# A change to a kernel

A Trainium2 kernel in raw Bass. Each change is traced through the code before it is run; then its result is given, and at the end why.

## The inputs

From the reference program:

~~~python
D_MODEL = 1024
BATCH = 1
SEQ = 128
DEPTH = 1
DEC_BATCH = 1
DEC_SEQ = 2048
PAST_LEN = 256
GRID_W = 64
MIX_WIDTH = D_MODEL
POOL_WINDOWS = (2, 4, 8, 16)
POOL_WIDTH = MIX_WIDTH // 4
POOL_GROUP = POOL_WIDTH // len(POOL_WINDOWS)
ATTN_WIDTH = MIX_WIDTH - POOL_WIDTH
N_HEADS = 6
HEAD_DIM = ATTN_WIDTH // (2 * N_HEADS)
V_DIM = 2 * HEAD_DIM
IN_WIDTH = POOL_WIDTH + 3 * ATTN_WIDTH
N_EXPERTS = 16
CAPACITY_FACTOR = 2
D_EXPERT = D_MODEL
ROPE_BASE = 10000.0
EPS = 1e-6
Q_BLOCK = 128
kernel_name = "hybrid_pool_diffattn_ec_moe_diffusion_step"
_drawn_inputs = setup_inputs
def setup_inputs(seed: int = 0) -> dict:
    key = jax.random.key(seed)
    ks = jax.random.split(key, 32)
    f32 = jnp.float32
    nrm = lambda k, shape, s: jax.random.normal(k, shape, f32) * s
    D = D_MODEL
    return {
        "x_prompt": nrm(ks[0], (BATCH, SEQ, D), 1.0),
        "x_sample": nrm(ks[1], (DEC_BATCH, DEC_SEQ, D), 1.0),
        "cache_k": nrm(ks[2], (DEC_BATCH, DEPTH, PAST_LEN, N_HEADS, 2, HEAD_DIM), 1.0),
        "cache_v": nrm(ks[3], (DEC_BATCH, DEPTH, PAST_LEN, N_HEADS, V_DIM), 1.0),
        "c": nrm(ks[4], (DEC_BATCH, D), 1.0),
        "c_ctx": nrm(ks[5], (D,), 1.0),
        "norm1_g": 1.0 + nrm(ks[6], (DEPTH, D), 0.02),
        "norm2_g": 1.0 + nrm(ks[7], (DEPTH, D), 0.02),
        "w_ada": nrm(ks[8], (DEPTH, D, 6 * D), 0.5 * D ** -0.5),
        "b_ada": nrm(ks[9], (DEPTH, 6 * D), 0.02),
        "w_in": nrm(ks[10], (DEPTH, D, IN_WIDTH), D ** -0.5),
        "q_norm_g": 1.0 + nrm(ks[11], (DEPTH, HEAD_DIM), 0.02),
        "k_norm_g": 1.0 + nrm(ks[12], (DEPTH, HEAD_DIM), 0.02),
        "lambda_q1": nrm(ks[13], (DEPTH, HEAD_DIM), 0.1),
        "lambda_k1": nrm(ks[14], (DEPTH, HEAD_DIM), 0.1),
        "lambda_q2": nrm(ks[15], (DEPTH, HEAD_DIM), 0.1),
        "lambda_k2": nrm(ks[16], (DEPTH, HEAD_DIM), 0.1),
        "subln_g": 1.0 + nrm(ks[17], (DEPTH, V_DIM), 0.02),
        "w_pool": nrm(ks[18], (DEPTH, len(POOL_WINDOWS), POOL_GROUP, POOL_GROUP), POOL_GROUP ** -0.5),
        "pool_scale": 1.0 + nrm(ks[19], (DEPTH, POOL_WIDTH), 0.1),
        "w_out": nrm(ks[20], (DEPTH, MIX_WIDTH, D), MIX_WIDTH ** -0.5),
        "w_router": nrm(ks[21], (DEPTH, D, N_EXPERTS), D ** -0.5),
        "w_gate": nrm(ks[22], (DEPTH, N_EXPERTS, D, D_EXPERT), D ** -0.5),
        "w_up": nrm(ks[23], (DEPTH, N_EXPERTS, D, D_EXPERT), D ** -0.5),
        "w_down": nrm(ks[24], (DEPTH, N_EXPERTS, D_EXPERT, D), D_EXPERT ** -0.5),
    }
def setup_inputs(seed=0):
    import zlib
    import numpy as np
    out = dict(_drawn_inputs(seed))
    spreads = {}
    factors = {'cache_k': 6.348,
     'cache_v': 5.296,
     'norm1_g': 2.875,
     'norm2_g': 8.0,
     'q_norm_g': 8.0,
     'k_norm_g': 3.16,
     'lambda_q1': 8.0,
     'lambda_k1': 8.0,
     'lambda_q2': 8.0,
     'lambda_k2': 8.0,
     'subln_g': 8.0,
     'pool_scale': 4.328}
    for name, (base, spread) in spreads.items():
        noise = np.random.default_rng([zlib.crc32(name.encode()), seed]).standard_normal(out[name].shape)
        drawn = base * np.exp(spread * noise) if base else spread * noise
        out[name] = __import__('jax').numpy.asarray(drawn.astype(out[name].dtype))
    for name, factor in factors.items():
        out[name] = (out[name] * factor).astype(out[name].dtype)
    return out
~~~

## The kernel

This version passes the check below. Parts that the changes do not touch are left out, as marked.

~~~python
from contextlib import ExitStack
import numpy as np
import concourse.bass as bass
from concourse import mybir
F32 = mybir.dt.float32
F32R = mybir.dt.float32r
BF16 = mybir.dt.bfloat16
U32 = mybir.dt.uint32
ALU = mybir.AluOpType
ACT = mybir.ActivationFunctionType
AX = mybir.AxisListType.X
P = 128
D = 1024
KD = D // P
T = 2048
TP = 128
NS = T // P
NT = NS + 1
PAST = 256
NPAST = PAST // P
H = 6
# ... lines 22 to 30 left out
CAPP = 2 * TP // NE
SLOTS = CAPP + CAP
PAD = 8
MODS = 6 * D
# ... lines 35 to 45 left out
class Slot:
    def __init__(self, h, i, j=None, odd=0, first=None):
        self.h, self.j, self.odd, self.first = h, j, odd, first
        self.i = i if j is None else first + 2 * j + odd
        ref = i if j is None else first + odd
        self.par = ref % 2
        self.prev_par = 1 - self.par if ref else 0
        self.zero = j is None and i == 0
        self.front, self.back, self.qkv, self.kq = kinds(h, ref)
def kinds(h, i):
    front = None if h < 1 or h > H else ("prompt" if i == NS else "sample")
    if i:
        back = None if h < 1 or h > H else "sample"
    else:
        back = "prompt" if h >= 2 else None
    return front, back, h < H, (h < H if i else 1 <= h <= H)
def previous(s):
    if s.j is not None:
        return Slot(s.h, None, s.j, s.odd - 1, s.first)
# ... lines 65 to 70 stand in the diff
    def __init__(self, sem, per, par=None, sync=None):
        self.sem, self.par, self.sync = sem, par, sync
        self.per, self.start, total = {}, {}, 0
        for step in all_steps():
            n = per(*step, *kinds(*step))
            if par is not None and step[1] % 2 != par:
# ... lines 77 to 86 left out
    def wait(self, eng, s, k=0):
        value = self.before(s) + k
        if isinstance(value, int):
            if value > 0:
                eng.wait_ge(self.sem, value)
        else:
            assert self.start[(s.h, s.first + s.odd)] + k > 0
            eng.wait_ge(self.sem, value)
            if self.sync and eng is self.sync[0]:
                eng.sem_inc(self.sync[1], 1)
PIECES_FROM, PIECES = 3, 12
PIECE = KD * 3 * P // PIECES
def run_steps(eng, h, body):
    first = PIECES_FROM + (2 if h <= 1 else 0)
# ... lines 101 to 107 left out
def stage_heads(nc, g, io, outs, held):
    GROUPS = ((0, 1024), (1024, KEYS))
    BLOCKS = KEYS // P
    TGROUPS = [[0, 1]] + [list(range(b, b + 4)) for b in range(2, BLOCKS, 4)]
    ACT_COPIES = 4
    W3 = 3 * P
    sems = []
    with ExitStack() as ctx:
# ... lines 116 to 124 left out
        def event(name, per, par=None):
# ... lines 126 to 133 left out
        w_lent = lent("w_lent", 4 * KD * W3)
# ... lines 135 to 157 left out
        on = sb("on", [P, P])
# ... lines 159 to 180 left out
        scT = sb("scT", [P, KD, 2])
# ... lines 182 to 200 left out
        mod = w_lent[0:2, other + 4096:other + 6144]
        rows_p = w_lent[:, other + 4096:other + 6144].rearrange("p (v d) -> p v d", v=2)
        rows_s = v[:].rearrange("p a b c -> p (a b c)")[:, BLOCKS * P:BLOCKS * P + 2 * D].rearrange("p (v d) -> p v d", v=2)
# ... lines 204 to 206 left out
        w_blk = ep
        p_tok = kTp_lent.rearrange("p (a n) -> p a n", a=2)
        picker = vp[0:2]
# ... lines 210 to 216 stand in the diff
        qT_dram = nc.dram_tensor("qT_d", (2, NS, P, 4 * P), F32).ap()
        def on_front(n_s, n_p):
            return lambda h, i, front, back, qkv, kq: {"sample": n_s, "prompt": n_p, None: 0}[front]
        def on_back(n_s, n_p):
            return lambda h, i, front, back, qkv, kq: {"sample": n_s, "prompt": n_p, None: 0}[back]
# ... lines 222 to 232 left out
        o_done, o_sq_done, oms_done, orr_done, on_done, oT_ready, o_hi, o_lo = (
# ... lines 234 to 239 left out
        ada2_done, mod2_done = (event(n, lambda h, i, f, b, qkv, kq: 1 if h == H and i < NS else 0)
                                for n in ("ada2_done", "mod2_done"))
        mod2_in, mod2_saved = sem("mod2_in"), sem("mod2_saved")
# ... lines 243 to 271 left out
        def groups_of(kind):
            return GROUPS if kind == "sample" else ((0, P),)
# ... lines 274 to 295 left out
        def _(sp):
# ... lines 297 to 333 left out
            def load_past(h):
# ... lines 335 to 343 left out
                sp.dma_start(v[:, h % 2, 0:NPAST, :],
                             io["cache_v"][0, 0].rearrange("(t p) h d -> p t h d", p=P)[:, :, h, :]).then_inc(past_in, 16)
            def save_out(s):
                o_lo.wait(sp, s, 1)
                tile, head = (s.i - 1, s.h - 1) if s.back == "sample" else (NS, s.h - 2)
                sp.dma_start(g.cat[bass.ds(tile, 1), :, 2 + head].rearrange("o p l c -> (o p) l c"),
                             cat[:, s.par].bitcast(F32)).then_inc(cat_saved[s.par].sem, 16)
# ... lines 351 to 357 left out
            def load_x(t):
                if t >= 4:
                    sp.wait_ge(xT_ready, 2 * (t - 3))
                src = io["x_sample"][0, t * P:t * P + P, :] if t < NS else io["x_prompt"][0]
                sp.dma_start(xt[:, t % 4, :], src).then_inc(x_in[t % 4], 16)
            def load_trig(t):
                if t >= 2:
                    sp.wait_ge(tab_made, 2 * (t - 1))
                sp.dma_start(trig[:, t % 2], io["rope_tables"][:, :, t, :]).then_inc(trig_in[t % 2], 16)
# ... lines 367 to 379 left out
            with nc.allow_non_contiguous_dma(reason="1024 small constants"):
                sp.dma_start(c_raw[:, 0, :], io["c"].rearrange("b (k p) -> p (b k)", p=P)).then_inc(c_in, 16)
                sp.dma_start(c_raw[:, 1, :], io["c_ctx"].rearrange("(k p) -> p k", p=P)).then_inc(c_in, 16)
            sp.dma_start(mod, io["b_ada"][0, 0:2 * D].partition_broadcast(2)).then_inc(b_in, 16)
            sp.dma_start(g1row, io["norm1_g"][0].partition_broadcast(2)).then_inc(g1_in, 16)
# ... lines 385 to 387 left out
            sp.dma_start(wp_raw, io["w_in"][0].rearrange("(k p) n -> p k n", p=P)[:, :, 0:POOL]).then_inc(wp_in, 16)
# ... lines 389 to 391 left out
            for n, name in enumerate(("lambda_q1", "lambda_k1", "lambda_q2", "lambda_k2")):
                sp.dma_start(parts[:, n, 0, :], io[name][0].partition_broadcast(P)).then_inc(lam_loaded, 16)
            with nc.allow_non_contiguous_dma(reason="128 small constants"):
                sp.dma_start(sg_raw[:], io["subln_g"][0].rearrange("(p o) -> p o", o=1)).then_inc(lam_loaded, 16)
            sp.dma_start(inv_w[:], io["pool_inv_width"]).then_inc(small_in, 16)
            sp.dma_start(edge[:], io["pool_edge"]).then_inc(small_in, 16)
            with nc.allow_non_contiguous_dma(reason="256 small constants"):
                sp.dma_start(pscale[:], io["pool_scale"][0].rearrange("(k p) -> p k", p=P)).then_inc(small_in, 16)
            for n, name in enumerate(("q_norm_g", "k_norm_g")):
                sp.dma_start(gains[:, 0, n, :], io[name][0].partition_broadcast(P)).then_inc(gains_in, 16)
                halves = io[name][0].rearrange("(a b c) -> a b c", a=2, b=2)
                for b in range(2):
                    dst = gains[:, 1, n, :].rearrange("p (a b c) -> p a b c", a=2, b=2)[:, :, b, :]
                    sp.dma_start(dst, halves[:, 1 - b, :].partition_broadcast(P)).then_inc(gains_in, 16)
            load_x(3)
            sp.wait_ge(blk_zero, 1)
            for n in range(4):
                r = 64 * (n % 2)
                sp.dma_start(w_blk[r:r + 64, n // 2, r:r + 64], io["w_pool"][0, n]).then_inc(blk_in, 16)
# ... lines 411 to 414 left out
            def first_pass(s):
# ... lines 416 to 432 left out
                if t == NS:
                    load_rows(Slot(1, 0), s)
# ... lines 435 to 441 stand in the diff
                if s.zero and s.h < H:
                    load_past(s.h)
                if s.h == 1 and s.zero:
                    for n in range(6, 10):
                        save_pooled(n)
                if s.j is not None:
                    t = Slot(s.h, None, s.j, s.odd + 1, s.first)
                else:
                    t = Slot(s.h, s.i + 1) if s.i < NS else Slot(s.h + 1, 0)
                p = previous(s)
                loads(t, s)
                if t.h == H and t.i < NS if t.j is None else t.h == H:
# ... lines 454 to 460 stand in the diff
                if s.zero and s.kq:
                    rot_done.wait(sp, s, 1)
# ... lines 463 to 468 left out
                if t.qkv and not t.zero:
                    cos_done.wait(sp, s, 1 if s.kq else 0)
                    sin_done.wait(sp, s, 2 if s.kq else 0)
                    load_tab(t)
            for t in range(NT):
# ... lines 474 to 482 stand in the diff
                sp.wait_ge(ev.sem, ev.total)
            sp.wait_ge(ctx_saved, 32 * H)
        def act_copies(s):
            return {"sample": ACT_COPIES, "prompt": 1, None: 0}[s.back]
        def dve_copies(s):
            return 5 - ACT_COPIES if s.back == "sample" else 0
# ... lines 489 to 491 left out
        def _(pe):
            def scores(s, c):
# ... lines 494 to 504 left out
                for n, (lo, hi) in enumerate(groups_of(s.front)):
# ... lines 506 to 511 left out
                    stationary = qT[:, s.par] if s.front == "sample" else qTp[:, head % 2]
                    at = lo if s.front == "sample" else 1024 * c
                    parts_of = [(lo, min(lo + 1024, hi)), (min(lo + 1024, hi), hi)]
# ... lines 515 to 521 stand in the diff
                            for x in range(first, last, 512):
                                y = min(x + 512, last)
                                keys = kT[:, head % 2, c, x:y] if s.front == "sample" else kTp[:, head % 2, c, :]
                                mm = nc.tensor.matmul(ps_s[:, at + x - lo:at + y - lo], lhs, keys, start=(half == 0),
                                                      stop=(half == 1))
                    mm.then_inc(s_ready.sem, 1)
            def turn(s, n):
                blocks = TGROUPS[n] if s.back == "sample" else [0]
                src = e[:, s.prev_par, 0] if s.back == "sample" else ep[:, 0]
# ... lines 531 to 541 stand in the diff
            def weighted(s, n):
                head = s.h - 1 if s.back == "sample" else s.h - 2
                blocks = TGROUPS[n] if s.back == "sample" else [0]
                if n < ACT_COPIES:
                    aT_act.wait(pe, s, n + 1)
                else:
                    aT_dve.wait(pe, s, n - ACT_COPIES + 1)
# ... lines 549 to 555 stand in the diff
                    last = BLOCKS - 1 if s.back == "sample" else 0
                    mm = nc.tensor.matmul(ps_m[:, 0:P], aT[:, n % 2, m * P:m * P + P], vals, start=(b == 0),
                                          stop=(b == last))
                mm.then_inc(pv_part.sem, 1)
            def attention_back(s):
                if s.back == "prompt":
# ... lines 562 to 571 left out
            def project(s, ks):
                if ks[0] == 0:
# ... lines 574 to 585 left out
                    o_done.wait(pe, s, 1 if s.back else 0)
# ... lines 587 to 592 left out
            def turn_past(s, turned):
# ... lines 594 to 596 left out
                o_lo.wait(pe, s)
# ... lines 598 to 605 left out
            def turn_kq(s):
# ... lines 607 to 609 left out
                o_lo.wait(pe, s)
# ... lines 611 to 628 left out
            def turn_out(s):
                on_done.wait(pe, s, 1)
                aT_dve.wait(pe, s, dve_copies(s))
                aT_act.wait(pe, s, act_copies(s))
                nc.tensor.transpose(ps_t[:, 0, 2 * P:3 * P], on[:], g.ident[:]).then_inc(oT_ready.sem, 1)
# ... lines 634 to 639 left out
            def spread_rows(j):
                for half in range(2):
                    src = (g1row, mod)[j][:, half * 512:half * 512 + 512]
# ... lines 643 to 645 left out
            def spread_prompt(n):
                j, half = 1 - n // 2, n % 2
                src = (g1row, mod)[j][:, half * 512:half * 512 + 512]
                if n:
                    pe.wait_ge(rows_p_copied, n)
                nc.tensor.matmul(ps_m[:], picker[:, 1, :], src, start=True, stop=True).then_inc(rows_p_ready, 1)
# ... lines 652 to 681 left out
            def mix_pool(n):
# ... lines 683 to 687 left out
                elif n >= 6 and n % 2:
                    kq_copied.wait(pe, Slot(1, 0))
# ... lines 690 to 695 left out
                src = pooled[:, fc, :] if q < 4 else pooled_p[:, fc, :]
                nc.tensor.matmul(mixed_at(n)[:, 0:nt * P], w_blk[:, fc, :], src, start=True, stop=True).then_inc(mix_ready, 1)
            def first_pass(s):
# ... lines 699 to 709 left out
                if s.kq:
                    turn_kq(s)
                else:
# ... lines 713 to 727 stand in the diff
                if s.front:
                    scores(s, 0)
                if s.back:
                    attention_back(s)
                if s.h == 1 and s.zero:
                    for n in (8, 9):
                        mix_pool(n)
                    pe.wait_ge(catp_hi, 10)
# ... lines 736 to 742 stand in the diff
                if s.j is None and s.i == 2 and s.h < H:
                    turn_past(s, s)
                if s.kq:
                    turn_kq(s)
                elif s.back:
                    turn_out(s)
# ... lines 749 to 758 left out
            spread_rows(0)
            turn_rows(0)
            for t in range(NT):
# ... lines 762 to 768 stand in the diff
                aT_ready.wait(act, s, n + 1)
                if s.h == 1 and s.j is None and s.i == 1 and n == 0:
                    act.wait_ge(cat_a_saved, 16 * cat_a_uses(10))
                    act.wait_ge(cat_b_saved, 32)
                pv_part.wait(act, s, max(n - 1, 0))
                w_ = len(TGROUPS[n]) * P if s.back == "sample" else P
                nc.scalar.copy(aT[:, n % 2, 0:w_], ps_t[:, n % 2, 0:w_]).then_inc(aT_act.sem, 1)
            def exps(s, c):
                negm_done.wait(act, s, c + 1)
                aT_ready.wait(act, s, 0)
                coef_done.wait(act, s, 0)
                for n, (lo, hi) in enumerate(groups_of(s.front)):
                    if s.front == "sample":
                        out, src, acc = e[:, s.par, c, lo:hi], ps_s[:, lo:hi], l3[:, s.par, c, n:n + 1]
                    else:
                        out, src, acc = ep[:, c, :], ps_s[:, 1024 * c:1024 * c + P], l3p[:, c, 0:1]
                    nc.scalar.activation(out, src, ACT.Exp, bias=negm[:, s.par, c:c + 1], scale=HD ** -0.5,
                                         accum_out=acc).then_inc(exp_done.sem, 1)
            def squares_kq(s):
                qk_copied.wait(act, s)
                ms_done.wait(act, s)
                for j in range(4):
                    nc.scalar.activation(qk2[:, j, :], qk[:, j, :], ACT.Square,
                                         accum_out=sq4[:, j:j + 1]).then_inc(sq_done.sem, 1)
# ... lines 793 to 798 stand in the diff
                nc.scalar.activation(o_sq[:], o[:], ACT.Square, accum_out=oss[:]).then_inc(o_sq_done.sem, 1)
            def split_kq(s):
                rot_done.wait(act, s, 1)
                kq_ready.wait(act, s)
                nc.scalar.copy(parts[:, :, 0, :].bitcast(F32R), rot[:]).then_inc(hi_done.sem, 1)
                nc.scalar.copy(parts[:, 0:2, 2, :].bitcast(F32R), rot[:, 0:2, :]).then_inc(hi_done.sem, 1)
            def split_past(s):
# ... lines 806 to 808 left out
                nc.scalar.copy(past_parts[:, :, :, 0, :].bitcast(F32R), past[:]).then_inc(past_hi, 1)
            def copy_projected(s):
# ... lines 811 to 813 left out
                nc.scalar.copy(qk[:].rearrange("p j d -> p (j d)"), projected(s)[:, 0:2 * P]).then_inc(qk_copied.sem, 1)
                if s.j is None and s.i == NS:
                    dst = vp[:, s.h % 2, :]
# ... lines 817 to 819 left out
                else:
                    dst = v[:, s.h % 2, bass.ds(NPAST + s.i, 1), :].rearrange("p o c -> p (o c)")
                nc.scalar.copy(dst, projected(s)[:, 2 * P:3 * P]).then_inc(v_copied.sem, 1)
            def split_piece(s):
                act.wait_ge(w_in, 48 * (s.h + 2))
                qkv_ready.wait(act, Slot(s.h, 1))
# ... lines 826 to 833 left out
            def copy_spread(j):
                act.wait_ge(rows_ready, 2 - j)
                for half in range(2):
                    src = (ps_s[:, half * 512:half * 512 + 512], ps_t[:, half, :])[j]
                    nc.scalar.copy(rows_s[:, j, half * 512:half * 512 + 512], src).then_inc(rows_copied, 1)
            def copy_prompt(n):
                j, half = 1 - n // 2, n % 2
                act.wait_ge(rows_p_ready, n + 1)
                nc.scalar.copy(rows_p[:, j, half * 512:half * 512 + 512], ps_m[:]).then_inc(rows_p_copied, 1)
            def high_rows(t):
                if t >= 2:
                    act.wait_ge(hT_saved[t % 2], 16 * (t // 2))
                    qkv_ready.wait(act, Slot(0, t - 1))
# ... lines 847 to 851 left out
            def copy_pool(t):
# ... lines 853 to 855 left out
                nc.scalar.copy(p_tok[:, t % 2, :], ps_s[:, 2048:2048 + POOL]).then_inc(p_copied, 1)
# ... lines 857 to 866 left out
            def split_rest(h):
                act.wait_ge(w_in, 48 * (h + 1))
                for n in range(PIECES):
                    sl = slice(PIECE * n, PIECE * n + PIECE)
                    nc.scalar.copy(flat(w[:, h % 2, 0])[:, sl], w_raw[:].rearrange("p k c n -> p (k c n)")[:, sl]).then_inc(w_hi, 1)
            def first_pass(s):
# ... lines 873 to 882 left out
                copy_pool(s.i)
                if s.i + 3 < NT:
                    square_rows(s.i + 3)
# ... lines 886 to 892 stand in the diff
                    for n in range(act_copies(s)):
                        copy_turned(s, n)
                if s.h == 1 and s.zero:
# ... lines 896 to 900 left out
                if s.front:
                    exps(s, 0)
                if s.back:
                    square_out(s)
                if s.kq:
                    split_kq(s)
                if s.j is None and s.i == 2 and s.h < H:
# ... lines 908 to 913 stand in the diff
                    copy_projected(s)
            act.wait_ge(c_packed, 1)
            nc.scalar.activation(scT[:], cT[:], ACT.Silu).then_inc(c_silu, 1)
# ... lines 917 to 919 left out
            nc.scalar.copy(wp[:, 0], wp_raw).then_inc(wp_hi, 1)
# ... lines 921 to 926 left out
            act.wait_ge(lam_step, 6)
            square_rows(2)
            for t in range(NT):
# ... lines 930 to 936 stand in the diff
                ms_done.wait(pool, s, 1)
                qkn_done.wait(pool, s)
                nc.gpsimd.tensor_tensor(r4[:], ms4[:], g.nhalf[:, 0:4], ALU.pow).then_inc(r4_done.sem, 1)
            def rotate(s):
# ... lines 941 to 958 left out
                if not s.zero and s.h:
                    pool.wait_ge(ctx_saved, 32 * s.h)
                nc.gpsimd.tensor_tensor(rot[:], cosp[:], sinp[:], ALU.add).then_inc(rot_done.sem, 1)
            def low_kq(s):
                hi_done.wait(pool, s, 1)
                rot_done.wait(pool, s, 1)
# ... lines 965 to 970 stand in the diff
            def first_pass(s):
                if s.kq:
# ... lines 973 to 976 left out
                    rsqrt_rows(s.i + 3)
            def body(s):
# ... lines 979 to 984 stand in the diff
                    nc.gpsimd.tensor_tensor(orr[:], oms[:], g.nhalf[:, 0:1], ALU.pow).then_inc(orr_done.sem, 1)
                if s.kq:
                    low_kq(s)
# ... lines 988 to 1005 left out
        def _(dve):
            def coefficient(s):
                exp_done.wait(dve, s)
                sums = l3[:, s.prev_par] if s.back == "sample" else l3p[:, :, 0:1]
                o_done.wait(dve, s)
                nc.vector.tensor_reduce(l[:], sums, AX, ALU.add).then_inc(l_sum.sem, 1)
                l_sum.wait(dve, s, 1)
                nc.vector.reciprocal(rl[:], l[:]).then_inc(l_rec.sem, 1)
                l_rec.wait(dve, s, 1)
                mixed.wait(dve, s)
                nc.vector.scalar_tensor_tensor(coef[:], l[:, 0:1], rl[:, 1:2], neglam[:], ALU.mult,
                                               ALU.mult).then_inc(coef_done.sem, 1)
                coef_done.wait(dve, s, 1)
            def mix(s, n):
                if s.back == "sample":
                    lo, hi = TGROUPS[n][0] * P, (TGROUPS[n][-1] + 1) * P
                    a, b = e[:, s.prev_par, 0, lo:hi], e[:, s.prev_par, 1, lo:hi]
                else:
                    a, b = ep[:, 0, :], ep[:, 1, :]
                nc.vector.scalar_tensor_tensor(a, b, coef[:], a, ALU.mult, ALU.add).then_inc(mixed.sem, 1)
            def maximum(s, c, n):
                lo, hi = groups_of(s.front)[n]
                at = lo if s.front == "sample" else 1024 * c
                per = len(groups_of(s.front))
                s_ready.wait(dve, s, per * c + n + 1)
                nc.vector.tensor_reduce(mx[:, c, n:n + 1], ps_s[:, at:at + hi - lo], AX, ALU.max).then_inc(mx_part.sem, 1)
            def negate(s, c):
                per = len(groups_of(s.front))
                mx_part.wait(dve, s, per * (c + 1))
                nc.vector.tensor_reduce(mxc[:, c:c + 1], mx[:, c, 0:per], AX, ALU.max).then_inc(mx_all.sem, 1)
                mx_all.wait(dve, s, c + 1)
                exp_done.wait(dve, s)
                nc.vector.tensor_scalar(negm[:, s.par, c:c + 1], mxc[:, c:c + 1], -HD ** -0.5, None,
                                        ALU.mult).then_inc(negm_done.sem, 1)
            def copy_turned(s, n):
                aT_ready.wait(dve, s, n + 1)
                pv_part.wait(dve, s, n - 1)
                w_ = len(TGROUPS[n]) * P
                nc.vector.tensor_copy(aT[:, n % 2, 0:w_], ps_t[:, n % 2, 0:w_]).then_inc(aT_dve.sem, 1)
# ... lines 1045 to 1074 left out
            def evacuate(s):
                pv_part.wait(dve, s, 5 if s.back == "sample" else 1)
                on_done.wait(dve, s)
                o_sq_done.wait(dve, s)
                nc.vector.tensor_scalar(o[:], ps_m[:, 0:P], rl[:, 0:1], None, ALU.mult).then_inc(o_done.sem, 1)
            def mean_square(s):
                o_sq_done.wait(dve, s, 1)
                orr_done.wait(dve, s)
                nc.vector.tensor_scalar(oms[:], oss[:], 1.0 / P, EPS, ALU.mult, ALU.add).then_inc(oms_done.sem, 1)
            def normal_out(s):
                orr_done.wait(dve, s, 1)
                oT_ready.wait(dve, s)
                nc.vector.tensor_scalar(on[:], o[:], orr[:], None, ALU.mult).then_inc(on_done.sem, 1)
            def split_out(s):
                oT_ready.wait(dve, s, 1)
                kq_ready.wait(dve, s, 2 if s.kq else 0)
                cat_saved[s.par].wait(dve, s, 0)
                turned = ps_t[:, 0, 2 * P:3 * P]
                nc.vector.tensor_scalar(cat[:, s.par, 0, :], turned, sg[:], None, ALU.mult).then_inc(o_hi.sem, 1)
                o_hi.wait(dve, s, 1)
                nc.vector.scalar_tensor_tensor(cat[:, s.par, 1, :], turned, sg[:],
                                               cat[:, s.par, 0, :].bitcast(F32), ALU.mult,
                                               ALU.subtract).then_inc(o_lo.sem, 1)
# ... lines 1098 to 1106 left out
            def scale_rows(t):
                rows = rows_s if t < NS else rows_p
# ... lines 1109 to 1123 left out
            def make_tab(s):
# ... lines 1125 to 1132 left out
                for n in range(2):
                    ins = nc.vector.tensor_tensor(
# ... lines 1135 to 1137 left out
                    ins.then_inc(tab_made, 1)
            def copy_pT(s):
# ... lines 1140 to 1143 left out
                dst = pT[:, :, PAD + s.i * P:PAD + s.i * P + P] if s.i < NS else pTp[:, :, PAD:PAD + TP]
                nc.vector.tensor_copy(dst, ps_t[:, 0, 2 * P:4 * P].rearrange("p (f n) -> p f n", f=2)).then_inc(pT_copied, 1)
            made = [0]
            def linked(ins):
                made[0] += 1
                ins.then_inc(chain, 1)
                dve.wait_ge(chain, made[0])
            def pool_sums(n):
# ... lines 1152 to 1154 left out
                src, out = (pT[:, fc, 512 * q:512 * q + e_], pooled) if q < 4 else (pTp[:, fc, :], pooled_p)
# ... lines 1156 to 1191 left out
            def first_pass(s):
# ... lines 1193 to 1208 left out
                make_tab(s)
                if t == 2:
                    past_low(s)
# ... lines 1212 to 1218 stand in the diff
                if s.back == "sample":
                    mix(s, 1)
                if s.h == 1 and s.zero:
# ... lines 1222 to 1250 left out
                if s.front:
                    for n in range(1, len(groups_of(s.front))):
                        maximum(s, 1, n)
                    negate(s, 1)
                if s.back:
                    normal_out(s)
                if s.j is None and s.i == 2 and s.h < H:
                    past_low(s)
                if s.kq:
# ... lines 1260 to 1275 stand in the diff
            for b in range(2):
                ins = nc.vector.tensor_copy(picker[:, b, :], g.ident[0:2, b:b + 1].broadcast_to([2, P]))
            ins.then_inc(picked, 1)
# ... lines 1279 to 1282 left out
            nc.vector.scalar_tensor_tensor(g1row, mod[:, D:2 * D], 1.0, g1row, ALU.add, ALU.mult).then_inc(a_row, 1)
# ... lines 1284 to 1296 left out
            nc.vector.tensor_reduce(lam2[:], lam_prod, AX, ALU.add).then_inc(lam_step, 1)
# ... lines 1298 to 1300 left out
            nc.vector.tensor_scalar(neglam[:], neglam[:], -LAMBDA_INIT, None, ALU.add).then_inc(lam_step, 1)
            nc.vector.tensor_scalar(sg[:], sg_raw[:], 1.0 - LAMBDA_INIT, None, ALU.mult).then_inc(lam_step, 1)
            dve.wait_ge(lam_step, 6)
            means(2)
            for t in range(NT):
# ... lines 1306 to 1312 stand in the diff
def stage_output(nc, g, io, outs, held):
    LOOP_FROM, LOOP_PAIRS = 3, 6
    sems = []
    with ExitStack() as ctx:
# ... lines 1317 to 1323 left out
        rows = sb("mod_rows", [P, 2, 3, D])
# ... lines 1325 to 1341 left out
        ps_t = ctx.enter_context(nc.psum_tensor("o_ps_t", [P, 2, 512], F32))
# ... lines 1343 to 1366 left out
        def _(sp):
# ... lines 1368 to 1373 left out
            def load(t, par, prompt, before):
# ... lines 1375 to 1378 left out
                src = io["x_prompt"][0] if prompt else io["x_sample"][0].rearrange("(t p) d -> t p d", p=P)[
                    tile_of(t)].rearrange("o p d -> (o p) d")
                sp.dma_start(xt[:, par, :], src).then_inc(x_in[par], 16)
            def store(t, par, prompt, before):
                hold(x1_done, t + 1)
                dst = outs["y_prompt"][0] if prompt else outs["y_sample"][0].rearrange("(t p) d -> t p d", p=P)[
                    tile_of(t)].rearrange("o p d -> (o p) d")
                sp.dma_start(dst, x1[:, par, :]).then_inc(x1_saved[par], 16)
# ... lines 1387 to 1389 left out
            def body(t, par, prompt, before):
                if isinstance(t, int):
                    if t + 1 < NT:
                        load(t + 1, 1 - par, int(t + 1 == NS), (t + 1) // 2)
                else:
                    load(t + 1, 1 - par, 0, None)
                store(t, par, prompt, before)
            for k in range(KD):
                sp.dma_start(w_raw[:, k, :], io["w_out"][0, k * P:k * P + P, :]).then_inc(wraw_in[k], 16)
                if k == 0:
                    load(0, 0, 0, 0)
            for b in range(2):
                for n, at in enumerate((2, 3, 4)):
                    sp.dma_start(rows[:, b, n, :], g.mod[b, at * D:at * D + D].partition_broadcast(P)).then_inc(rows_in, 16)
# ... lines 1404 to 1410 left out
        def _(pe):
            def turn(t, par):
                wait_positive(pe, h2_done, t + 1)
                wait_positive(pe, h2T_done, 2 * t)
                for half in range(2):
                    for k in range(4 * half, 4 * half + 4):
                        mm = nc.tensor.transpose(ps_t[:, half, (k % 4) * P:(k % 4) * P + P], h2[:, par, k * P:k * P + P],
                                                 g.ident[:])
                    mm.then_inc(h2T_ready, 1)
# ... lines 1420 to 1450 left out
        def _(dve):
# ... lines 1452 to 1460 left out
            def softmax(t):
# ... lines 1462 to 1469 left out
                dst = g.aff[:, bass.ds(t, 1), :].rearrange("p o e -> p (o e)")
# ... lines 1471 to 1510 left out
            def body(t, par, prompt, before):
                if not (isinstance(t, int) and t == 0):
                    copies(t - 1)
                    exponentials(t - 1)
                wait_positive(act, x1_done, t + 1)
                wait_positive(act, ss_done, t)
                wait_positive(act, ms_done, t)
                nc.scalar.activation(junk[:], x1[:, par, :], ACT.Square, accum_out=ss[:, par:par + 1]).then_inc(ss_done, 1)
# ... lines 1519 to 1523 left out
            def body(t, par, prompt, before):
                wait_positive(pool, ms_done, t + 1)
                wait_positive(pool, scaled, t - 1)
                nc.gpsimd.tensor_tensor(rinv[:, par:par + 1], ms[:, par:par + 1], g.nhalf[:, 0:1],
                                        ALU.pow).then_inc(rinv_done, 1)
            clear_spent(pool, spent)
            run_tiles(pool, body)
def stage_select(nc, g, held):
    ROUNDS, STEPS = 10, 8
    sems = []
    with ExitStack() as ctx:
# ... lines 1535 to 1547 left out
        same = sb("same", [P, P], BF16)
# ... lines 1549 to 1564 left out
        ps_rp = ctx.enter_context(nc.psum_tensor("ps_rp", [P, 512], F32))
        ps_w = ctx.enter_context(nc.psum_tensor("ps_w", [P, 4, 512], F32))
# ... lines 1567 to 1596 left out
        def _(dve):
# ... lines 1598 to 1606 left out
            for n in range(2):
                rows = slice(8 * n, 8 * n + 8 + n)
                src = g.aff[:, rows, :].rearrange("p t (o e) -> p t o e", o=1)
# ... lines 1610 to 1680 left out
        def _(act):
            for n in (0, 2, 4):
                act.wait_ge(turned, n + 1)
                src = ps_w[:, n, :] if n < 4 else ps_rp[:, 0:P]
                nc.scalar.copy(affT[:, 512 * n:min(512 * n + 512, NT * P)], src).then_inc(turned_s, 1)
        @block.tensor
        def _(pe):
# ... lines 1688 to 1692 left out
            def turn(n):
                pe.wait_ge(spread, n // 2 + 1 if n < 4 else 2)
                for t in range(4 * n, min(4 * n + 4, NT)):
                    at = (t % 4) * P
                    mm = nc.tensor.transpose(ps_w[:, n, at:at + P] if n < 4 else ps_rp[:, 0:P],
                                             wide[:, t].rearrange("p k e -> p (k e)"), g.ident[:])
                mm.then_inc(turned, 1)
# ... lines 1700 to 1722 left out
def stage_experts(nc, g, io, outs):
    SLABS = 12
    RAW, RING = 4, 3
    TILES = ((0, P), (CAPP, P), (CAPP + P, P))
    sems = []
    with ExitStack() as ctx:
# ... lines 1729 to 1777 left out
        def _(sp):
            sp.dma_start(gate2[:, 0, :], g.mod[0, 5 * D:6 * D].partition_broadcast(P)).then_inc(gate2_in, 16)
            sp.dma_start(gate2[:, 1, :], g.mod[1, 5 * D:6 * D].partition_broadcast(P)).then_inc(gate2_in, 16)
            def body(e, before, more):
                for s in range(SLABS):
                    n = SLABS * e + s
                    wait_positive(sp, w_lo, n - RAW + 1)
                    if not isinstance(e, int):
                        sp.sem_inc(passed, 1)
                    name, q = ("w_down", s - 8) if s >= 8 else ("w_gate" if s % 2 == 0 else "w_up", s // 2)
                    src = io[name][0].rearrange("e (k p) n -> e p k n", p=P)
                    src = src[bass.ds(e, 1), :, :, 256 * q:256 * q + 256]
                    dst = raw[:, s % RAW, :].rearrange("p (k n) -> p k n", n=256)
                    sp.dma_start(dst, src.rearrange("o p k n -> (o p) k n")).then_inc(raw_in[s % RAW], 16)
            run_experts(sp, body)
        @block.gpsimd
        def _(pool):
# ... lines 1795 to 1798 left out
            def gather(e):
                hold(idx_done, e + 1)
                hold(xT_ready, KD * e)
                for n in range(3):
                    rows = CAPP if n == 0 else P
# ... lines 1804 to 1806 left out
            def scatter(e):
# ... lines 1808 to 1810 left out
                for n in range(3):
                    rows = CAPP if n == 0 else P
                    dst = outs["y_prompt"][0] if n == 0 else outs["y_sample"][0]
                    nc.gpsimd.indirect_dma_start(dst, bass.IndirectOffsetOnAxis(i_cur[0:rows, n:n + 1], 0),
                                                 y[0:rows, n, :], None, compute_op=ALU.add).then_inc(added, 16)
            def body(e, before, more):
                if more:
                    gather(e + 1)
                scatter(e)
# ... lines 1820 to 1824 left out
        def _(pe):
# ... lines 1826 to 1833 left out
            def turn(e, k):
                if k == 0:
                    wait_positive(pe, gathered, 48 * e + 48)
                    wait_positive(pe, found_done, 2 * e + 2)
                bank = turned_at(e, k)
                wait_positive(pe, xT_lo, k - 3 if isinstance(e, int) and e == 0 else KD * e + k)
                for n in range(2):
                    nc.tensor.transpose(bank[:, CAPP + n * P:CAPP + n * P + P], xg[:, 1 + n, k * P:k * P + P],
                                        g.ident[:])
                nc.tensor.transpose(bank[:, 0:CAPP], xg[0:CAPP, 0, k * P:k * P + P], g.ident[0:CAPP, 0:CAPP]
                                    ).then_inc(xT_ready, 1)
            def turn_back(e, d):
# ... lines 1846 to 1848 left out
                for f in range(2):
                    at = ((2 * d + f) % 4) * P
# ... lines 1851 to 1955 left out
        def _(dve):
            def one_hot(e):
                wait_positive(dve, listed, e)
                at = g.place[:, :, bass.ds(e, 1)]
# ... lines 1960 to 2000 left out
            def result(e, half):
                wait_positive(dve, yT_turned, 4 * e + 2 * half + 2)
                wait_positive(dve, moved, 2 * e + 2)
                for m in range(3):
                    rows = CAPP if m == 0 else P
# ... lines 2006 to 2043 left out
def build(nc, io, outs, stop=None):
    g = Bag()
    g.mod = nc.dram_tensor("mod_d", (2, MODS), F32).ap()
# ... lines 2047 to 2088 left out
        rows = slice(64 * (w % 2), 64 * (w % 2) + 64)
# ... lines 2090 to 2100 left out
def kernel(**inputs):
# ... lines 2102 to 2107 left out
    io = {name: nc.dram_tensor(name, a.shape, F32, kind="ExternalInput").ap() for name, a in arrays.items()}
    outs = {name: nc.dram_tensor(name, shape, F32, kind="ExternalOutput").ap() for name, shape in _OUTS}
# ... lines 2110 to 2112 left out
~~~

## The check

Each version is built for the chip and then run in the instruction-level simulator with its race detector on. The run must end, and the outputs must be finite and agree with the reference within bounds. A version can fail by a data race, a semaphore race, a deadlock, NaN or inf, wrong values, a read of memory that it has not written, or a refusal by the build. The simulator fills memory that was never written with NaN and refuses most reads of bytes that still belong to an earlier tile. The race detector takes semaphore waits and drains, with what follows from them, as order. Queue order serves between TensorE's matmuls and transposes, except in the row-tile case below; on another engine it does not order a compute instruction's write after an earlier compute instruction's read, whatever the distance. It also counts as data races, when nothing orders them, two engines on one PSUM bank and 32-partition quadrant, reads included; two matmuls from different row tiles of one tiling mode into one bank and quadrant; and two Pool instructions in which different Q7 cores both read or both write the same 16 partitions, the cores being counted from each operand's start partition. A wait on an engine's compute instruction covers its earlier compute instructions. Most reads of SBUF or PSUM bytes last written under another tensor's name are refused, padding included.

## Change 1, to the kernel above

~~~diff
--- before.py
+++ after.py
@@ -65,6 +65,8 @@
     if s.i:
         return Slot(s.h, s.i - 1)
     return Slot(s.h - 1, NS) if s.h else None
+def late(s):
+    return s.h == H and not s.zero
 def all_steps():
     return [(h, i) for h in range(H + 1) for i in range(NT)] + [(H + 1, 0)]
 class Event:
@@ -210,7 +212,8 @@
         cat_a = aT[:].rearrange("p a n -> p (a n)").rearrange("p (t l n) -> p t l n", t=4, l=2)
         cat_b = e_lent[:, 8192:9216].rearrange("p (t l n) -> p t l n", t=4, l=2)
         slab2 = w_lent[:, 0:4096].rearrange("p (r k n) -> p r k n", r=2, k=KD)
-        mod2 = w_lent[0:2, 4096:8192]
+        mod2 = w_lent[:, 4096:4096 + 1024]
+        bias2 = w_lent[:, 5120:5120 + 1024]
         ps_s = ctx.enter_context(nc.psum_tensor("ps_s", [P, 5 * 512], F32))
         ps_t = ctx.enter_context(nc.psum_tensor("ps_t", [P, 2, 512], F32))
         ps_m = ctx.enter_context(nc.psum_tensor("ps_m", [P, 512], F32))
@@ -435,7 +438,11 @@
             def load_half(t, prior):
                 if t.zero:
                     qkv_ready.wait(sp, prior, 1)
-                    sp.dma_start(mod2, io["b_ada"][0, 2 * D:MODS].partition_broadcast(2)).then_inc(mod2_in, 16)
+                    bias = io["b_ada"][0, 2 * D:MODS].rearrange("(i j c) -> j i c", j=4, c=64)
+                    for j in range(4):
+                        for b in range(2):
+                            dst = bias2[32 * j + b:32 * j + b + 1].rearrange("p (i c) -> p i c", c=64)
+                            sp.dma_start(dst, bias[j:j + 1]).then_inc(mod2_in, 16)
                 ada2_done.wait(sp, prior, 0)
                 sp.dma_start(slab2[:, t.par], w_ada[:, :, bass.ds(2 * D + 256 * t.i, 256)]).then_inc(slab2_in[t.par].sem, 16)
             def body(s):
@@ -454,7 +461,10 @@
                     load_half(t, s)
                 if p.kq and not p.zero:
                     save_q(p)
-                if p.back:
+                if late(s) and late(p):
+                    if late(previous(p)):
+                        save_out(previous(p))
+                elif p.back:
                     save_out(p)
                 if s.zero and s.h + 1 < H:
                     load_weights(s.h + 1)
@@ -474,9 +484,13 @@
                 first_pass(Slot(0, t))
             for h in range(1, H + 1):
                 run_steps(sp, h, body)
-            mod2_done.wait(sp, Slot(H, NS))
-            sp.dma_start(g.mod[:, 2 * D:MODS], mod2).then_inc(mod2_saved, 16)
-            sp.wait_ge(mod2_saved, 16)
+            sp.wait_ge(mod2_done.sem, NS + 4)
+            rows = g.mod[:, 2 * D:MODS].rearrange("b (i j c) -> j b i c", j=4, c=64)
+            for j in range(4):
+                src = mod2[32 * j:32 * j + 2].rearrange("p (i c) -> p i c", c=64)
+                sp.dma_start(rows[j], src).then_inc(mod2_saved, 16)
+            sp.wait_ge(mod2_saved, 64)
+            save_out(Slot(H, NS - 1))
             save_out(Slot(H, NS))
             save_out(Slot(H + 1, 0))
             for ev in cat_saved + qT_saved:
@@ -515,7 +529,7 @@
                     for first, last in parts_of:
                         if first == last:
                             continue
-                        if first > lo and c == 0 and s.back == "sample":
+                        if first > lo and c == 0 and s.back == "sample" and not late(s):
                             turn(s, 0)
                         for half in range(2):
                             lhs = stationary[:, (2 * c + half) * P:(2 * c + half + 1) * P]
@@ -531,11 +545,13 @@
                 mixed.wait(pe, s, n + 1)
                 if n == 0:
                     kq_copied.wait(pe, s)
-                    o_lo.wait(pe, s)
+                    o_lo.wait(pe, previous(s) if late(previous(s)) else s)
                     aT_dve.wait(pe, s)
                     aT_act.wait(pe, s)
                 elif n >= 2:
                     aT_act.wait(pe, s, n - 1)
+                if n == 2 and late(s):
+                    o_lo.wait(pe, s)
                 for m, b in enumerate(blocks):
                     mm = nc.tensor.transpose(ps_t[:, n % 2, m * P:m * P + P], src[:, b * P:b * P + P], g.ident[:])
                 mm.then_inc(aT_ready.sem, 1)
@@ -549,7 +565,7 @@
                 if n == 0:
                     qk_copied.wait(pe, s)
                     v_copied.wait(pe, s)
-                    mod2_done.wait(pe, s)
+                    mod2_done.wait(pe, s, 1 if late(s) and (s.j is not None or s.i < NS) else 0)
                     o_done.wait(pe, s)
                 for m, b in enumerate(blocks):
                     vals = v[:, head % 2, b, :] if s.back == "sample" else vp[:, head % 2, :]
@@ -713,15 +729,43 @@
                     turn_pool(s)
             def modulation_half(s):
                 slab2_in[s.par].wait(pe, s, 16)
-                o_done.wait(pe, s, 1 if s.back else 0)
+                o_done.wait(pe, s, 0 if late(s) else 1)
                 qk_copied.wait(pe, s)
                 v_copied.wait(pe, s)
                 mod2_done.wait(pe, s)
                 for k in range(KD):
-                    mm = nc.tensor.matmul(ps_m[0:2, 0:256], scT[:, k, :], slab2[:, s.par, k, :], start=(k == 0),
-                                          stop=(k == KD - 1))
+                    for j in range(4):
+                        mm = nc.tensor.matmul(ps_m[32 * j:32 * j + 2, 0:64], scT[:, k, :],
+                                              slab2[:, s.par, k, 64 * j:64 * j + 64], start=(k == 0), stop=(k == KD - 1))
                 mm.then_inc(ada2_done.sem, 1)
+            def late_body(s):
+                p = previous(s)
+                scores(s, 0)
+                if s.j is not None or s.i < NS:
+                    modulation_half(s)
+                turn(s, 0)
+                weighted(s, 0)
+                if late(p):
+                    turn_out(p)
+                turn(s, 1)
+                scores(s, 1)
+                turn(s, 2)
+                weighted(s, 1)
+                turn(s, 3)
+                weighted(s, 2)
+                turn(s, 4)
+                weighted(s, 3)
+                weighted(s, 4)
+            def last_body(s):
+                turn(s, 0)
+                weighted(s, 0)
+                turn_out(previous(s))
+                o_lo.wait(pe, s)
+                turn_out(s)
             def body(s):
+                if late(s):
+                    late_body(s)
+                    return
                 if s.h == 1 and s.zero:
                     for n in (6, 7):
                         mix_pool(n)
@@ -736,7 +780,7 @@
                     pe.wait_ge(catp_lo, 10)
                 if s.front:
                     scores(s, 1)
-                if s.h == H and (s.j is not None or s.i < NS):
+                if s.h == H:
                     modulation_half(s)
                 if s.qkv:
                     project(s, range(4))
@@ -762,7 +806,7 @@
                 first_pass(Slot(0, t))
             for h in range(1, H + 1):
                 run_steps(pe, h, body)
-            body(Slot(H + 1, 0))
+            last_body(Slot(H + 1, 0))
         @block.scalar
         def _(act):
             def copy_turned(s, n):
@@ -793,6 +837,11 @@
                 sq_done.wait(act, s, 4)
                 r4_done.wait(act, s)
                 nc.scalar.activation(ms4[:], sq4[:], ACT.Copy, bias=EPS, scale=1.0 / HD).then_inc(ms_done.sem, 1)
+            def keep_half(s):
+                ada2_done.wait(act, s, 1)
+                for j in range(4):
+                    ins = nc.scalar.copy(mod2[32 * j:32 * j + 2, bass.ds(64 * s.i, 64)], ps_m[32 * j:32 * j + 2, 0:64])
+                ins.then_inc(mod2_done.sem, 1)
             def square_out(s):
                 o_done.wait(act, s, 1)
                 oms_done.wait(act, s)
@@ -886,7 +935,24 @@
                 if s.kq:
                     split_kq(s)
                 copy_projected(s)
+            def late_body(s):
+                if late(previous(s)):
+                    square_out(previous(s))
+                if s.j is not None or s.i < NS:
+                    keep_half(s)
+                copy_turned(s, 0)
+                exps(s, 0)
+                for n in range(1, ACT_COPIES):
+                    copy_turned(s, n)
+                exps(s, 1)
+            def last_body(s):
+                square_out(previous(s))
+                copy_turned(s, 0)
+                square_out(s)
             def body(s):
+                if late(s):
+                    late_body(s)
+                    return
                 if s.kq:
                     squares_kq(s)
                 if s.back:
@@ -908,6 +974,8 @@
                     split_past(s)
                 if pieces(s):
                     split_piece(s)
+                if s.h == H:
+                    keep_half(s)
                 if s.front:
                     exps(s, 1)
                 if s.qkv:
@@ -930,7 +998,7 @@
                 first_pass(Slot(0, t))
             for h in range(1, H + 1):
                 run_steps(act, h, body)
-            body(Slot(H + 1, 0))
+            last_body(Slot(H + 1, 0))
         @block.gpsimd
         def _(pool):
             def rsqrt_kq(s):
@@ -965,6 +1033,14 @@
                 kq_ready.wait(pool, s)
                 nc.gpsimd.tensor_tensor(parts[:, :, 1, :].bitcast(F32R), rot[:], parts[:, :, 0, :],
                                         ALU.subtract).then_inc(lo_done.sem, 1)
+            def add_bias(s):
+                pool.wait_ge(mod2_in, 16 * 8)
+                mod2_done.wait(pool, s)
+                orr_done.wait(pool, s)
+                for j in range(4):
+                    rows = slice(32 * j, 32 * j + 2)
+                    nc.gpsimd.tensor_tensor(mod2[rows], mod2[rows], bias2[rows], ALU.add).then_inc(mod2_done.sem, 1)
+                pool.wait_ge(mod2_done.sem, NS + 4)
             def rsqrt_rows(t):
                 pool.wait_ge(msx_done, t + 1)
                 nc.gpsimd.tensor_tensor(rinv[:, t:t + 1], ms[:, t:t + 1], g.nhalf[:, 0:1], ALU.pow).then_inc(rinv_done, 1)
@@ -979,6 +1055,8 @@
                 if s.kq:
                     rsqrt_kq(s)
                     rotate(s)
+                if late(s) and s.j is None and s.i == NS:
+                    add_bias(s)
                 if s.back:
                     oms_done.wait(pool, s, 1)
                     on_done.wait(pool, s)
@@ -1212,7 +1290,45 @@
                 if s.kq:
                     copy_kq(s)
                 copy_pT(s)
+            def late_body(s):
+                p = previous(s)
+                if late(p):
+                    evacuate(p)
+                    mean_square(p)
+                maximum(s, 0, 0)
+                if late(p):
+                    normal_out(p)
+                coefficient(s)
+                mix(s, 0)
+                for n in range(1, len(groups_of(s.front))):
+                    maximum(s, 0, n)
+                negate(s, 0)
+                mix(s, 1)
+                if late(p):
+                    split_out(p)
+                for n in range(2, 5):
+                    mix(s, n)
+                for n in range(len(groups_of(s.front))):
+                    maximum(s, 1, n)
+                negate(s, 1)
+                for n in range(ACT_COPIES, 5):
+                    copy_turned(s, n)
+            def last_body(s):
+                p = previous(s)
+                evacuate(p)
+                mean_square(p)
+                coefficient(s)
+                mix(s, 0)
+                normal_out(p)
+                split_out(p)
+                evacuate(s)
+                mean_square(s)
+                normal_out(s)
+                split_out(s)
             def body(s):
+                if late(s):
+                    late_body(s)
+                    return
                 if s.back:
                     coefficient(s)
                     mix(s, 0)
@@ -1260,16 +1376,8 @@
                     copy_kq(s)
                 if pieces(s):
                     split_piece(s)
-                if s.h == H and (s.j is not None or s.i < NS):
-                    add_half(s)
                 if s.back:
                     split_out(s)
-            def add_half(s):
-                ada2_done.wait(dve, s, 1)
-                if s.zero:
-                    dve.wait_ge(mod2_in, 16)
-                at = mod2[:, bass.ds(256 * s.i, 256)]
-                nc.vector.tensor_tensor(at, ps_m[0:2, 0:256], at, ALU.add).then_inc(mod2_done.sem, 1)
             dve.wait_ge(c_in, 32)
             nc.vector.tensor_copy(cT[:], c_raw[:].rearrange("p b k -> p k b")).then_inc(c_packed, 1)
             dve.wait_ge(g.consts, 3)
@@ -1306,7 +1414,7 @@
                 first_pass(Slot(0, t))
             for h in range(1, H + 1):
                 run_steps(dve, h, body)
-            body(Slot(H + 1, 0))
+            last_body(Slot(H + 1, 0))
 def wait_positive(eng, sem, value):
     if not isinstance(value, int) or value > 0:
         eng.wait_ge(sem, value)
~~~

### Trace

1. Hunks in order.
   - `late(s)`: true for h == H, not zero.
   - `mod2`, `bias2`: w_lent columns 4096:5120 and 5120:6144, now on all partitions.
   - SP: eight bias DMAs on `mod2_in`; deferred `save_out`; end waits `NS + 4`, four stores, two extra saves.
   - PE: no `turn` inside late scores, moved `o_lo` waits, four column-tile matmuls into ps_m, `late_body`, `last_body`.
   - ACT: `keep_half`, late order.
   - Pool: `add_bias`.
   - DVE: late order; `add_half` removed.

2. Layout. w_lent has 4·8·384 = 12288 columns, so the halves split at 6144. `slab2` is 0:4096 and `bias2` ends at exactly 6144, inside the even-head half. Head 5 uses the other half, and `qkv_ready.wait(sp, prior, 1)` with prior (5,16) precedes the DMAs. The columns (i j c) are 16·4·64 = 4096. Step i covers 256 columns and piece j lands on rows 32j, 32j+1 at columns 64i. The store uses the same (i j c) map, so values go to the right places: bias rows are 32j+b and `g.mod` row b matches scT column b.

3. Modulation matmul. Outputs are `ps_m[32 * j:32 * j + 2, 0:64]`, with K = 128, M = 2, N = 64. Could four interleaved groups in one bank clear each other? The Trainium skill's PSUM page makes the zero region bank × written quadrants, and calls groups in different quadrants independent. Each j owns a quadrant, and all share one row tile, so no row-tile conflict arises. Starts 0/32/64/96 are the allowed column tiles.

4. ps_m handovers. At (H,1): `o_done` before(s) covers the evacuation of (H,0), and `mod2_done` ≥ 1 covers the earlier ACT read. At a middle step i = 7, `o_done` includes evacuate(6), which DVE now issues at the start of step 7. Then `weighted(s, 0)` waits `mod2_done` before + 1 = 8, after `keep_half`. At i = 16 there is no modulation, and the wait is 16. At (H,0), o_done + 1 still precedes the matmul. ACT's four reads carry one increment on the last, which covers the earlier ones.

5. Semaphore `mod2_done`. ACT makes 16 increments. Pool waits 16 before adding its four. Could a wait for 16 be met by a Pool increment? No: Pool increments only after `mod2_done.wait(pool, s)` at (H,16), value 16. SP and Pool wait 20, which needs all. `mod2_in` waits 128 = 8·16, the full total.

6. Pool cores. Each add starts at 32j, so core 0 serves partitions 32j..32j+15, while a 128-partition pow uses core 2j there. Earlier pow: `orr_done.wait(pool, s)` covers through (H,15). Later pow: `pool.wait_ge(mod2_done.sem, NS + 4)` comes first. The adds themselves use one core on disjoint partitions. The operands are SBUF, which Pool may access.

7. ps_t bank 0. Late turn 0 writes columns 0:256 and `turn_out(p)` writes 256:384. Before turn 0, `o_lo.wait(pe, previous(s))` covers the split of s-2, the last one that has a transpose in the bank; `aT_dve` covers DVE's copy 4 of p. Does ACT still read turn 0 when `turn_out(p)` writes? `weighted(s, 0)` waits aT_act + 1 just before it. DVE reads the transpose while PE writes turn 1 in bank 1; turn 2 returns to bank 0 after `o_lo.wait(pe, s)`, which counts p. Turn 4 waits aT_act 3, so copy 2 has finished. At (H,1), previous is not late and the full wait is taken.

8. aT slots. Copy n = 2 waits pv_part 1, n = 3 waits 2, and DVE's n = 4 waits 3. PE order `weighted(s, 2)`, `turn(s, 4)`, `weighted(s, 3)` provides three finished groups before copy 4 is needed. No cycle.

9. A late step run as a machine, i = 7, p = 6. PE's `scores(s, 0)` needs earlier exps; ACT ended step 6 with them (its printed waits on negm, though the scores waits are left out). DVE evacuates p, then `mean_square` needs ACT's `square_out(p)`, first in ACT's step. Pool makes orr(6), DVE `normal_out(6)`, `coefficient`, mix 0. PE turns 0, ACT copies after `keep_half`, PE weights, then transposes on(6). DVE reaches `split_out(6)` after negate 0 and mix 1. `exps(s, 0)` needs negate 0 only; scores(1) needs turn 1, mixed 2. Everything advances.

10. Deferred reuse. `rl` is read by evacuate(p) and rewritten in `coefficient(s)` after `o_done.wait(dve, s)`, which now covers evacuate(p). `o` is guarded by on_done and o_sq_done; `orr` by on_done on Pool; `on` by oT_ready. e[s.par] and l3[s.par] are guarded by aT_ready and coef_done. mx and mxc are rewritten only behind maxima whose waits cover the older reads.

11. SP saves. Body 3 saves (H,1), body 16 saves (H,14), the end saves 15, 16 and (H+1,0): each once, while (H,0) goes at body 1. DVE's split(6) at step 7 needs the save of 4, issued in body 6. No cycle, and `load_half` precedes the save in each body. In loop form, odd = -2 gives par (3-2)%2 = 1 and i = 1+2j, consistent; the code of `before` is left out, but o_lo rises evenly by one per step.

12. `last_body`. PE turn 0, weighted, `turn_out(H,16)`, then `o_lo.wait(pe, s)` before the second transpose at the same columns. `weighted` waits o_done for (H,16) and DVE evacuates that first. ACT squares p, copies, squares s, matching DVE's order. split_out(H+1,0) needs the cat save of (H,16), which SP issues after `mod2_saved` 64; that depends on add_bias, which needs only ACT's 16, the bias and orr(15). It ends.

13. Forecast. No fault found. The riskiest accesses are the deferred transpose in ps_t bank 0, closed by `o_lo.wait(pe, s)` at n == 2, and the Pool adds on offset partitions, closed by the waits around them. Remaining doubt lies in left-out waits of scores and `before`. The version should pass.

Verdict before the run: it passes the check (chance of passing: 77 in 100).

### Result

The version passed the check. It also gave the right result on a Trainium2 chip.

## Why change 1 passed

A near version failed with a data race:

~~~text
RaceCondition: Serialization hazard (Pool instruction with Q7 core 2 reading SBUF partitions 32-47 then Pool instruction with Q7 core 0 reading SBUF partitions 32-47): the earlier instruction is Pool instruction #741 and engine Pool is only synchronized with Pool instructions through #740 when the current instruction issues; two Q7 cores both reading, or both writing, the same 16 SBUF partitions at the same time can corrupt data and hang the Pool engine (seen on trn2 hardware). Make the Pool engine wait for the earlier instruction's completion before it issues the current one.
Earlier instruction:
[cut]
~~~

From that version to this one:

~~~diff
--- before.py
+++ after.py
@@ -485,5 +485,5 @@
             for h in range(1, H + 1):
                 run_steps(sp, h, body)
-            sp.wait_ge(mod2_done.sem, NS + 1)
+            sp.wait_ge(mod2_done.sem, NS + 4)
             rows = g.mod[:, 2 * D:MODS].rearrange("b (i j c) -> j b i c", j=4, c=64)
             for j in range(4):
@@ -1037,8 +1037,9 @@
                 pool.wait_ge(mod2_in, 16 * 8)
                 mod2_done.wait(pool, s)
+                orr_done.wait(pool, s)
                 for j in range(4):
                     rows = slice(32 * j, 32 * j + 2)
-                    ins = nc.gpsimd.tensor_tensor(mod2[rows], mod2[rows], bias2[rows], ALU.add)
-                ins.then_inc(mod2_done.sem, 1)
+                    nc.gpsimd.tensor_tensor(mod2[rows], mod2[rows], bias2[rows], ALU.add).then_inc(mod2_done.sem, 1)
+                pool.wait_ge(mod2_done.sem, NS + 4)
             def rsqrt_rows(t):
                 pool.wait_ge(msx_done, t + 1)
~~~

The riskiest place is `add_bias`, where Pool adds on rows starting at 32j run between full-height `orr` pows. Cores are counted from the operand's start partition. A pow starting at 0 gives partitions 32-47 to core 2; the add with j = 1, rows 32-33, gives them to core 0.

The near version's message reports exactly that: core 2 reading 32-47, then core 0 reading 32-47, with Pool synchronized only through #740 and the earlier instruction being #741. The pair is likely the pow of (H,15) and the add of j = 1; j = 0 does not conflict, since core 0 serves 0-15 both times.

Waiting for `mod2_done` at 16 does not cover that pow. The added `orr_done.wait(pool, s)` does: at (H,16) it counts the pows through (H,15). In the other direction, the pow of (H,16) is held by `pool.wait_ge(mod2_done.sem, NS + 4)`: 16 increments from `keep_half` plus 4 from the adds make 20, and SP waits for the same 20. No run shows that second hazard alone.

The rule comes from the check and the message: Pool must wait for the earlier instruction's completion. The Trainium skill's GPSIMD page likewise says consecutive Pool instructions are no barrier between cores.

The trace in hindsight. The decisive step is 6: it set core 0 on 32j..32j+15 against core 2j of the pow, and closed both directions with the `orr_done` wait and the wait for `NS + 4`. The counts of steps 5 and 12 hold: 16 + 4 = 20, 8·16 = 128 for `mod2_in`, 4·16 = 64 for `mod2_saved`.

One detail of step 1 is false: it lists two extra saves at SP's end, but the diff adds only `save_out(Slot(H, NS - 1))`; the saves of `Slot(H, NS)` and `Slot(H + 1, 0)` were there before, and step 11 counts the three correctly.

Step 9 (exps before scores), step 10 (`mx` and `mxc`, stated without quoted waits) and step 11 (`before`) lean partly on left-out lines. The pass settles those doubts for the simulator. The correct chip result is one observation and does not by itself prove the ordering.

To carry over. When Pool instructions on operands starting at 32, 64 or 96 are put among Pool instructions starting at partition 0, recompute which core serves each 16 partitions and look for a completion wait on Pool both before and after the new ones.
